# A change to a kernel

A Trainium2 kernel in Tile. Each change is traced through the code before it is run; then its result is given, and at the end why.

## The inputs

From the reference program:

~~~python
D_MODEL = 1024
BATCH = 1
SEQ = 1024
DEPTH = 1
N_MEM = 256
SB_HEADS = 8
SB_HEAD_DIM = 64
SB_WIDTH = SB_HEADS * SB_HEAD_DIM
ML_HEADS = 4
ML_HEAD_DIM = 128
ML_WIDTH = ML_HEADS * ML_HEAD_DIM
ML_CONV = 4
ML_CHUNK = 128
XA_HEADS = 4
XA_HEAD_DIM = 128
XA_WIDTH = XA_HEADS * XA_HEAD_DIM
N_BRANCH = 3
D_FF = 2816
FF_CONV = 3
Q_BLOCK = 128
EPS = 1e-6
IN_SIZES = (SB_WIDTH, SB_WIDTH, SB_WIDTH, ML_WIDTH, ML_WIDTH, ML_WIDTH, ML_WIDTH,
            ML_HEADS, ML_HEADS, XA_WIDTH, N_BRANCH * D_MODEL)
IN_TOTAL = sum(IN_SIZES)
kernel_name = 'stickbreak_mlstm_memxattn_convffn_hybrid'
_drawn_inputs = setup_inputs
def setup_inputs(seed: int = 0) -> dict:
    key = jax.random.key(seed)
    ks = jax.random.split(key, 24)
    def nrm(k, shape, scale):
        return jax.random.normal(k, shape, jnp.float32) * scale
    def gain(k, shape):
        return 1.0 + 0.02 * jax.random.normal(k, shape, jnp.float32)
    return {
        'x': nrm(ks[0], (BATCH, SEQ, D_MODEL), 1.0),
        'mem': nrm(ks[1], (BATCH, N_MEM, D_MODEL), 1.0),
        'g_mix': gain(ks[2], (DEPTH, D_MODEL)),
        'w_in': nrm(ks[3], (DEPTH, D_MODEL, IN_TOTAL), D_MODEL ** -0.5),
        'ml_conv_w': nrm(ks[4], (DEPTH, ML_CONV, 2 * ML_WIDTH), ML_CONV ** -0.5),
        'ml_conv_b': nrm(ks[5], (DEPTH, 2 * ML_WIDTH), 0.01),
        'ml_b_i': nrm(ks[6], (DEPTH, ML_HEADS), 0.1),
        'ml_b_f': jnp.linspace(3.0, 6.0, ML_HEADS, dtype=jnp.float32)[None, :] + nrm(ks[7], (DEPTH, ML_HEADS), 0.1),
        'ml_g_out': gain(ks[8], (DEPTH, ML_HEADS, ML_HEAD_DIM)),
        'g_mem': gain(ks[9], (DEPTH, D_MODEL)),
        'w_mem_kv': nrm(ks[10], (DEPTH, D_MODEL, 2 * XA_WIDTH), D_MODEL ** -0.5),
        'xa_g_q': gain(ks[11], (DEPTH, XA_HEAD_DIM)),
        'xa_g_k': gain(ks[12], (DEPTH, XA_HEAD_DIM)),
        'w_sb_out': nrm(ks[13], (DEPTH, SB_WIDTH, D_MODEL), SB_WIDTH ** -0.5),
        'w_ml_out': nrm(ks[14], (DEPTH, ML_WIDTH, D_MODEL), ML_WIDTH ** -0.5),
        'w_xa_out': nrm(ks[15], (DEPTH, XA_WIDTH, D_MODEL), XA_WIDTH ** -0.5),
        'w_o': nrm(ks[16], (DEPTH, D_MODEL, D_MODEL), D_MODEL ** -0.5),
        'g_ffn': gain(ks[17], (DEPTH, D_MODEL)),
        'w_up': nrm(ks[18], (DEPTH, D_MODEL, 2 * D_FF), D_MODEL ** -0.5),
        'ff_conv_w': nrm(ks[19], (DEPTH, FF_CONV, 2 * D_FF), FF_CONV ** -0.5),
        'ff_conv_b': nrm(ks[20], (DEPTH, 2 * D_FF), 0.01),
        'w_down': nrm(ks[21], (DEPTH, D_FF, D_MODEL), D_FF ** -0.5),
    }
def setup_inputs(seed=0):
    import zlib
    import numpy as np
    out = dict(_drawn_inputs(seed))
    spreads = {}
    factors = {'g_mix': 4.01,
     'ml_conv_b': 64.0,
     'ml_b_i': 200.0,
     'ml_g_out': 96.2,
     'g_mem': 8.0,
     'xa_g_q': 8.0,
     'xa_g_k': 8.0,
     'g_ffn': 13.711,
     'ff_conv_b': 27.327}
    for name, (base, spread) in spreads.items():
        noise = np.random.default_rng([zlib.crc32(name.encode()), seed]).standard_normal(out[name].shape)
        drawn = base * np.exp(spread * noise) if base else spread * noise
        out[name] = __import__('jax').numpy.asarray(drawn.astype(out[name].dtype))
    for name, factor in factors.items():
        out[name] = (out[name] * factor).astype(out[name].dtype)
    return out
~~~

## The kernel

This version passes the check below.

~~~python
import math
from contextlib import ExitStack
import concourse.bass as bass
import concourse.tile as tile
from concourse import mybir
from concourse.masks import make_identity
from concourse._compat import with_exitstack
F32 = mybir.dt.float32
F32R = mybir.dt.float32r
AF = mybir.ActivationFunctionType
ALU = mybir.AluOpType
AX = mybir.AxisListType
PSUM = bass.MemoryType.PSUM
DRAM = bass.MemoryType.DRAM
P = 128
D = 1024
S = 1024
HALF = 512
KT = D // P
NMEM = 256
SBH, SBD = 8, 64
MLH, MLD = 4, 128
XAH, XAD = 4, 128
DFF = 2816
NF = DFF // P
NCH = S // P
EPS = 1e-6
NEG = -1.0
C_GMIX, C_GMEM, C_GFFN, C_CW, C_CB, C_GOUT, C_GQ, C_GK, C_FW, C_FB, C_BI, C_BF, C_END = (
    0, 8, 16, 24, 56, 64, 68, 69, 70, 202, 246, 247, 248)
T_SBQ, T_SBK, T_MLQ, T_MLK, T_MLO, T_XAQ, T_GATE = 0, 4, 8, 12, 16, 20, 24
@with_exitstack
def tile_hybrid_layer(ctx: ExitStack, tc: tile.TileContext, xT, memT, vecs, w_t, w_n, w_kv, w_if,
                      w_br, w_o, w_up, w_dn, outT):
    nc = tc.nc
    const = ctx.enter_context(tc.tile_pool(name="const", bufs=1))
    sb = ctx.enter_context(tc.tile_pool(name="sb", bufs=1))
    ps = ctx.enter_context(tc.tile_pool(name="ps", bufs=2, space=PSUM))
    dr = ctx.enter_context(tc.tile_pool(name="dr", bufs=1, space=DRAM))
    uid = [0]
    def nm(s):
        uid[0] += 1
        return f"{s}_{uid[0]}"
    BUFS = {"h": 16, "pg": 16, "sf": 4, "xk": 1, "xv": 1, "raw": 2, "whi": 2, "wlo": 2, "hf": 8,
            "mw": 8, "sm": 24}
    def T(shape, tag, dt=F32, bufs=None):
        return sb.tile(shape, dt, tag=tag, name=nm(tag), bufs=bufs or BUFS[tag])
    def page(tag="pg", dt=F32):
        return T([P, S], tag, dt)
    def half(dt=F32):
        return T([P, HALF], "hf", dt)
    def small(n, p=P):
        return T([p, n], "sm")
    def bank(tag):
        return ps.tile([P, HALF], F32, tag=tag, name=nm("ps_" + tag), bufs=2)
    def dtile(shape, name):
        return dr.tile(shape, F32, tag=name, name=name)
    def hs(h):
        return slice(h * HALF, (h + 1) * HALF)
    def ts(t):
        return slice(t * P, (t + 1) * P)
    ident = const.tile([P, P], F32, tag="ident", name="ident")
    make_identity(nc, ident)
    ones = const.tile([P, P], F32, tag="ones", name="ones")
    nc.vector.memset(ones, 1.0)
    nhalf = const.tile([P, 8], F32, tag="nhalf", name="nhalf")
    nc.vector.memset(nhalf, -0.5)
    vec = const.tile([P, C_END], F32, tag="vec", name="vec")
    def col(i, n=1):
        return vec[:, i:i + n]
    def split(src, hi, lo, eng=None):
        nc.scalar.activation(hi, src, AF.Copy)
        (eng or nc.vector).tensor_sub(lo, src, hi.bitcast(F32))
    def wsplit(src, tag=None):
        raw = T([P, S], "raw")
        nc.sync.dma_start(raw, src)
        hi = T([P, S], tag or "whi", F32R)
        lo = T([P, S], tag or "wlo", F32R)
        split(raw, hi, lo)
        return hi, lo
    def mm3(out, lh, ll, rh, rl, start, stop):
        nc.tensor.matmul(out, lh, rh, start=start, stop=False)
        nc.tensor.matmul(out, lh, rl, start=False, stop=False)
        nc.tensor.matmul(out, ll, rh, start=False, stop=stop)
    def rstd_cols(ps_cols, n, width):
        c = small(8)[:, :n]
        nc.vector.tensor_scalar(c, ps_cols, 1.0 / width, EPS, op0=ALU.mult, op1=ALU.add)
        r = small(8)[:, :n]
        nc.gpsimd.tensor_tensor(r, c, nhalf[:, :n], op=ALU.pow)
        return r
    def rstd_rows(acc, n):
        nt = n // P
        pc = bank("tr")
        for t in range(nt):
            nc.tensor.matmul(pc[:, t:t + 1], acc[:, ts(t)], ones[:, :1], start=True, stop=True)
        r = rstd_cols(pc[:, :nt], nt, D)
        dg = half()
        for t in range(nt):
            nc.vector.tensor_scalar(dg[:, ts(t)], ident, r[:, t:t + 1], None, op0=ALU.mult)
        pb = bank("tr")
        nc.tensor.matmul(pb[:, :n], ones, dg[:, :n], start=True, stop=True)
        return pb[:, :n]
    def norm_split(src, g, rows, hi, lo):
        n = src.shape[-1]
        t = half()[:, :n]
        nc.vector.scalar_tensor_tensor(t, src, g, rows, op0=ALU.mult, op1=ALU.mult)
        split(t, hi, lo)
    nc.sync.dma_start(vec, vecs)
    mraw = [page() for _ in range(2)]
    for i in range(2):
        nc.sync.dma_start(mraw[i].rearrange("p (k m) -> p k m", k=4),
                          memT[4 * i:4 * i + 4].rearrange("k p m -> p k m"))
    msq = [page() for _ in range(2)]
    for i in range(2):
        nc.scalar.activation(msq[i], mraw[i], AF.Square)
    nc.vector.tensor_add(msq[0], msq[0], msq[1])
    nc.vector.tensor_add(msq[0][:, :512], msq[0][:, :512], msq[0][:, 512:])
    nc.vector.tensor_add(msq[0][:, :256], msq[0][:, :256], msq[0][:, 256:512])
    mrow = rstd_rows(msq[0][:, :NMEM], NMEM)
    mh = [page(dt=F32R) for _ in range(2)]
    ml = [page(dt=F32R) for _ in range(2)]
    for k in range(KT):
        c = slice((k % 4) * NMEM, (k % 4 + 1) * NMEM)
        norm_split(mraw[k // 4][:, c], col(C_GMEM + k), mrow, mh[k // 4][:, c], ml[k // 4][:, c])
    gqk = const.tile([P, 1], F32, tag="gqk", name="gqk")
    nc.vector.tensor_mul(gqk, col(C_GQ), col(C_GK))
    xk = T([P, XAH, NMEM], "xk", bufs=1)
    xv = T([P, 2, XAH * XAD], "xv", bufs=1)
    for which in range(2):
        pm = [bank("pj") for _ in range(2)]
        for b in range(4):
            wh, wl = wsplit(w_kv[which, b])
            for m in range(2):
                for kk in range(2):
                    k = 2 * b + kk
                    c = slice((k % 4) * NMEM + m * P, (k % 4) * NMEM + (m + 1) * P)
                    mm3(pm[m], mh[k // 4][:, c], ml[k // 4][:, c], wh[:, hs(kk)], wl[:, hs(kk)],
                        k == 0, k == KT - 1)
        for m in range(2):
            if which == 1:
                nc.scalar.activation(xv[:, m, :], pm[m], AF.Copy)
                continue
            ss = small(8)
            junk = half()
            for h in range(XAH):
                nc.scalar.activation(junk[:, ts(h)], pm[m][:, ts(h)], AF.Square,
                                     accum_out=ss[:, h:h + 1])
            r = rstd_cols(ss[:, :XAH], XAH, XAD)
            kn = half()
            for h in range(XAH):
                nc.vector.tensor_scalar(kn[:, ts(h)], pm[m][:, ts(h)], r[:, h:h + 1], None, op0=ALU.mult)
            pt = bank("tr")
            for h in range(XAH):
                nc.tensor.transpose(pt[:, ts(h)], kn[:, ts(h)], ident)
            nc.vector.tensor_scalar(xk[:, :, ts(m)], pt.rearrange("p (h m) -> p h m", h=XAH),
                                    gqk, None, op0=ALU.mult)
    hh = [page("h", F32R) for _ in range(KT)]
    hl = [page("h", F32R) for _ in range(KT)]
    for h in (1, 0):
        xr = []
        for i in range(4):
            t = page()
            nc.sync.dma_start(t.rearrange("p (k r) -> p k r", k=2),
                              xT[2 * i:2 * i + 2, :, hs(h)].rearrange("k p r -> p k r"))
            xr.append(t)
        acc = page()
        nc.scalar.activation(acc, xr[0], AF.Square)
        for i in range(1, 4):
            sq = page()
            nc.scalar.activation(sq, xr[i], AF.Square)
            nc.vector.tensor_add(acc, acc, sq)
        nc.vector.tensor_add(acc[:, :HALF], acc[:, :HALF], acc[:, HALF:])
        rows = rstd_rows(acc[:, :HALF], HALF)
        for k in range(KT):
            norm_split(xr[k // 2][:, hs(k % 2)], col(C_GMIX + k), rows, hh[k][:, hs(h)], hl[k][:, hs(h)])
    def proj(src, rh, rl, consume, halves=(1, 0), tag="pj"):
        wh, wl = wsplit(src)
        for h in halves:
            p = bank(tag() if callable(tag) else tag)
            for k in range(KT):
                mm3(p, wh[:, ts(k)], wl[:, ts(k)], rh[k][:, hs(h)], rl[k][:, hs(h)], k == 0, k == KT - 1)
            consume(h, p)
    def proj_in(i, consume):
        proj(w_t[i], hh, hl, consume)
    def proj_nat(which, consume):
        ws = [wsplit(w_n[which, b], "pg") for b in range(4)]
        for t in range(NCH - 1, -1, -1):
            p = bank("pj")
            for k in range(KT):
                wh, wl = ws[k // 2]
                mm3(p, hh[k][:, ts(t)], hl[k][:, ts(t)], wh[:, hs(k % 2)], wl[:, hs(k % 2)],
                    k == 0, k == KT - 1)
            consume(t, p)
    def sb_qk(p):
        qs = [page(dt=F32R) for _ in range(2)]
        ks = [page(dt=F32R) for _ in range(2)]
        kl = page(dt=F32R)
        A, B = slice(0, 64), slice(64, 128)
        def eq(h, b):
            c = hs(h)
            nc.scalar.activation(qs[0][A, c], b[A], AF.Copy)
            nc.scalar.activation(qs[1][B, c], b[B], AF.Copy)
            nc.vector.tensor_sub(qs[0][B, c], b[A], qs[0][A, c].bitcast(F32))
            nc.vector.tensor_sub(qs[1][A, c], b[B], qs[1][B, c].bitcast(F32))
        def ek(h, b):
            c = hs(h)
            nc.scalar.activation(ks[0][A, c], b[A], AF.Copy)
            nc.scalar.activation(ks[1][B, c], b[B], AF.Copy)
            nc.scalar.activation(ks[0][B, c], b[A], AF.Copy)
            nc.scalar.activation(ks[1][A, c], b[B], AF.Copy)
            nc.vector.tensor_sub(kl[A, c], b[A], ks[0][A, c].bitcast(F32))
            nc.vector.tensor_sub(kl[B, c], b[B], ks[1][B, c].bitcast(F32))
        proj_in(T_SBQ + p, eq)
        proj_in(T_SBK + p, ek)
        return qs, ks, kl
    y_d = [dtile([4, P, S], f"y{b}_d") for b in range(3)]
    def store_y(b, j, h, src_ps):
        t = half()
        nc.scalar.activation(t, src_ps, AF.Copy)
        nc.sync.dma_start(y_d[b][j, :, hs(h)], t)
    def sb_attn(p, st):
        qs, ks, kl = st
        pv = None
        for rb in range(NCH - 1, -1, -1):
            n = (NCH - rb) * P
            nb = n // P
            if rb % 4 == 3:
                pv = bank("pv")
            sg, F = [], []
            for a in range(2):
                g, f = page("sf"), page("sf")
                for o in range(0, n, HALF):
                    w = min(HALF, n - o)
                    z = bank("z")
                    c = slice(rb * P + o, rb * P + o + w)
                    nc.tensor.matmul(z[:, :w], qs[a][:, ts(rb)], ks[a][:, c], start=True, stop=False)
                    q = slice(64 * a, 64 * a + 64)
                    nc.tensor.matmul(z[:, :w], qs[a][q, ts(rb)], kl[q, c], start=False, stop=True)
                    nc.scalar.activation(f[:, o:o + w], z[:, :w], AF.Sigmoid, scale=-0.125)
                    nc.scalar.activation(g[:, o:o + w], z[:, :w], AF.Sigmoid, scale=0.125)
                nc.gpsimd.affine_select(out=f[:, :P], in_=f[:, :P], pattern=[[1, P]], compare_op=ALU.is_gt,
                                        fill=1.0, base=0, channel_multiplier=-1)
                nc.gpsimd.affine_select(out=g[:, :P], in_=g[:, :P], pattern=[[1, P]], compare_op=ALU.is_gt,
                                        fill=0.0, base=0, channel_multiplier=-1)
                nc.vector.tensor_tensor_scan(f[:, :n], f[:, :n], f[:, :n], 1.0, op0=ALU.mult, op1=ALU.bypass)
                nc.vector.tensor_mul(g[:, 1:n], g[:, 1:n], f[:, 0:n - 1])
                sg.append(g)
            for o in range(0, nb, 4):
                m = min(4, nb - o)
                wt = []
                for a in range(2):
                    pt = bank("tr")
                    for j in range(m):
                        nc.tensor.transpose(pt[:, ts(j)], sg[a][:, ts(o + j)], ident)
                    t = half()
                    nc.scalar.activation(t[:, :m * P], pt[:, :m * P], AF.Copy)
                    wt.append(t)
                for j in range(m):
                    s = rb + o + j
                    for a in range(2):
                        nc.tensor.matmul(
                            pv[64 * a:64 * a + 64, ts(rb % 4)],
                            sbv[s // 2][:, s % 2, (2 * p + a) * 64:(2 * p + a + 1) * 64],
                            wt[a][:, ts(j)], start=(o + j == 0), stop=(o + j == nb - 1))
            if rb % 4 == 0:
                store_y(0, p, rb // 4, pv)
    st = sb_qk(0)
    sbv = [T([P, 2, HALF], "pg") for _ in range(4)]
    def ev_sbv(t, p):
        nc.scalar.activation(sbv[t // 2][:, t % 2, :], p, AF.Copy)
    proj_nat(0, ev_sbv)
    wraw = T([P, KT, 8], "hf")
    nc.sync.dma_start(wraw, w_if.rearrange("p (k n) -> p k n", n=8))
    wif = T([P, KT, P], "pg", F32R)
    nc.vector.memset(wif.bitcast(F32), 0.0)
    for g in range(2):
        src = wraw[:, :, 4 * g:4 * g + 4]
        hi = wif[:, :, 32 * g:32 * g + 4]
        nc.scalar.activation(hi, src, AF.Copy)
        nc.vector.tensor_sub(wif[:, :, 64 + 32 * g:68 + 32 * g], src, hi.bitcast(F32))
    if_d = dtile([2, MLH, S], "if_d")
    for h in (1, 0):
        p = bank("pj")
        for k in range(KT):
            nc.tensor.matmul(p[:100], wif[:, k, :100], hh[k][:, hs(h)], start=(k == 0), stop=False)
            nc.tensor.matmul(p[:100], wif[:, k, :100], hl[k][:, hs(h)], start=False, stop=(k == KT - 1))
        for g in range(2):
            a, b = half(), half()
            nc.scalar.activation(a[:MLH], p[64 + 32 * g:68 + 32 * g], AF.Copy)
            nc.vector.scalar_tensor_tensor(b[:MLH], p[32 * g:32 * g + 4], vec[:MLH, C_BI + g:C_BI + g + 1],
                                           a[:MLH], op0=ALU.add, op1=ALU.add)
            nc.sync.dma_start(if_d[g, :, hs(h)], b[:MLH])
    R = NCH * MLH
    def rows_tile():
        return T([R, P], "mw")
    gi, gf = rows_tile(), rows_tile()
    for g, t in ((0, gi), (1, gf)):
        nc.sync.dma_start(t, if_d[g].rearrange("h (c t) -> c h t", t=P))
    e = rows_tile()
    nc.scalar.activation(e, gf, AF.Abs)
    nc.scalar.activation(e, e, AF.Exp, scale=-1.0)
    u = rows_tile()
    nc.vector.tensor_scalar(u, e, 1.0, None, op0=ALU.add)
    lu = rows_tile()
    nc.scalar.activation(lu, u, AF.Ln)
    nc.vector.scalar_tensor_tensor(e, u, 1.0, e, op0=ALU.subtract, op1=ALU.subtract)
    nc.vector.reciprocal(u, u)
    nc.vector.tensor_mul(e, e, u)
    nc.vector.tensor_sub(lu, lu, e)
    bcur = rows_tile()
    nc.vector.scalar_tensor_tensor(bcur, gf, 0.0, lu, op0=ALU.min, op1=ALU.subtract)
    def suffix(cur, op):
        s = 1
        while s < P:
            nxt = rows_tile()
            nc.vector.tensor_tensor(nxt[:, :P - s], cur[:, :P - s], cur[:, s:], op=op)
            nc.vector.tensor_copy(nxt[:, P - s:], cur[:, P - s:])
            cur = nxt
            s *= 2
        return cur
    bcum = suffix(bcur, ALU.add)
    ga = T([R, P], "ga", bufs=1)
    nc.vector.tensor_sub(ga, gi, bcum)
    amax = suffix(ga, ALU.max)
    bl_d = dtile([2, R], "bl_d")
    nc.sync.dma_start(bl_d[0].rearrange("(r o) -> r o", o=1), bcum[:, 0:1])
    nc.sync.dma_start(bl_d[1].rearrange("(r o) -> r o", o=1), amax[:, 0:1])
    last = small(16, MLH)
    for g in range(2):
        nc.sync.dma_start(last[:, 8 * g:8 * g + 8].rearrange("h (c o) -> h c o", o=1),
                          bl_d[g].rearrange("(c h o) -> h c o", h=MLH, o=1))
    mp = small(8, MLH)
    nc.vector.memset(mp, 0.0)
    for c in range(NCH - 1, 0, -1):
        nc.vector.tensor_scalar(mp[:, c - 1:c], mp[:, c:c + 1], last[:, 8 + c:9 + c], last[:, c:c + 1],
                                op0=ALU.max, op1=ALU.add)
    mp_d = dtile([NCH, MLH], "mp_d")
    nc.sync.dma_start(mp_d.rearrange("c (h o) -> h c o", o=1), mp.rearrange("h (c o) -> h c o", o=1))
    mprev = small(1, R)
    nc.sync.dma_start(mprev, mp_d.rearrange("c (h o) -> (c h) o", o=1))
    gm = T([R, P], "gm", bufs=1)
    nc.vector.tensor_scalar(gm, amax, mprev, -1.0, op0=ALU.max, op1=ALU.mult)
    ge = rows_tile()
    nc.scalar.activation(ge, gm, AF.Exp, bias=mprev)
    gw = rows_tile()
    nc.scalar.activation(gw, ga, AF.Exp, bias=gm[:, 0:1])
    gfl = rows_tile()
    nc.vector.tensor_sub(gfl, gm, bcum)
    nc.scalar.activation(gfl, gfl, AF.Exp)
    me_d = dtile([2, R, P], "me_d")
    nc.sync.dma_start(me_d[0], gm)
    nc.sync.dma_start(me_d[1], ge)
    pt = bank("tr")
    for i, t in enumerate((ga, gw, gfl)):
        nc.tensor.transpose(pt[:, i * R:(i + 1) * R], t, ident[:R, :R])
    cols = const.tile([P, 3, R], F32, tag="cols", name="cols")
    nc.vector.tensor_copy(cols.rearrange("p a r -> p (a r)"), pt[:, :3 * R])
    for p in range(4):
        sb_attn(p, st)
        if p < 3:
            st = sb_qk(p + 1)
    KAP = (0.5, 0.5 / math.sqrt(MLD))
    cw = const.tile([P, 40], F32, tag="cw", name="cw")
    for g in range(2):
        for a, b, n in ((0, C_CW, 16), (32, C_CB, 4)):
            nc.vector.tensor_scalar(cw[:, a + g * n:a + (g + 1) * n], col(b + g * n, n), KAP[g], None,
                                    op0=ALU.mult)
    def conv(h, p, taps, bias, out, halo):
        n = len(taps)
        nc.scalar.activation(out, p, AF.Identity, bias=bias, scale=taps[0])
        for s in range(1, n):
            nc.vector.scalar_tensor_tensor(out[:, :HALF - s], p[:, s:], taps[s], out[:, :HALF - s],
                                           op0=ALU.mult, op1=ALU.add)
        if h == 1:
            nc.vector.tensor_copy(halo[:, :n - 1], p[:, :n - 1])
        else:
            for s in range(1, n):
                nc.vector.scalar_tensor_tensor(out[:, HALF - s:], halo[:, :s], taps[s], out[:, HALF - s:],
                                               op0=ALU.mult, op1=ALU.add)
    def ml_qk(i):
        out = page()
        g = i // 4
        halo = small(4)
        taps = [cw[:, 4 * i + 3 - s:4 * i + 4 - s] for s in range(4)]
        def ev(h, p):
            y, th = half(), half()
            conv(h, p, taps, cw[:, 32 + i:33 + i], y, halo)
            nc.scalar.activation(th, y, AF.Tanh, scale=0.5 / KAP[g])
            nc.vector.scalar_tensor_tensor(out[:, hs(h)], th, 1.0, y, op0=ALU.add, op1=ALU.mult)
        proj_in(T_MLQ + i, ev)
        return out
    def ml_o(j):
        out = page("sf")
        def ev(h, p):
            c = hs(h)
            nc.scalar.activation(out[:, c], p, AF.Tanh, scale=0.5)
            nc.vector.tensor_scalar(out[:, c], out[:, c], 1.0, 0.5, op0=ALU.add, op1=ALU.mult)
        proj_in(T_MLO + j, ev)
        return out
    def ml_chunk(g, c, q, k, o, state):
        hd = (2 * g, 2 * g + 1)
        me = T([P, 2, 2, P], "hf")
        for i in range(2):
            nc.sync.dma_start(me[:, i].rearrange("p h t -> p (h t)"),
                              me_d[i, 4 * c + 2 * g:4 * c + 2 * g + 2].rearrange("h t -> (h t)")
                              .partition_broadcast(P))
        nc.gpsimd.affine_select(out=me[:, 0], in_=me[:, 0], pattern=[[0, 2], [-1, P]], compare_op=ALU.is_ge,
                                fill=-1e30, base=0, channel_multiplier=1)
        dt_ = T([P, 2, P], "mw")
        qt = T([P, 2, P], "mw")
        for i, h in enumerate(hd):
            r = 4 * c + h
            nc.scalar.activation(dt_[:, i], me[:, 0, i], AF.Exp, bias=cols[:, 0, r:r + 1])
            nc.gpsimd.tensor_mul(qt[:, i], q[i][:, ts(c)], me[:, 1, i])
        pz = bank("z")
        for i in range(2):
            nc.tensor.matmul(pz[:, ts(i)], k[i][:, ts(c)], q[i][:, ts(c)], start=True, stop=True)
        nc.vector.tensor_mul(dt_.rearrange("p h t -> p (h t)"), dt_.rearrange("p h t -> p (h t)"), pz[:, :2 * P])
        vx = vext[c // 2]
        pn = bank("pv")
        first = state[0] is None
        for i, h in enumerate(hd):
            o_ = pn[:, i * 129:(i + 1) * 129]
            if not first:
                nc.tensor.matmul(o_, qt[:, i], state[0][:, i], start=True, stop=False)
            nc.tensor.matmul(o_, dt_[:, i], vx[:, c % 2, h], start=first, stop=True)
        if c > 0:
            kw = T([P, 2, P], "mw")
            pk = bank("tr")
            for i, h in enumerate(hd):
                nc.tensor.transpose(pk[:, ts(i)], k[i][:, ts(c)], ident)
            for i, h in enumerate(hd):
                r = 4 * c + h
                nc.vector.tensor_scalar(kw[:, i], pk[:, ts(i)], cols[:, 1, r:r + 1], None, op0=ALU.mult)
            pst = bank("z")
            for i, h in enumerate(hd):
                nc.tensor.matmul(pst[:, i * 129:(i + 1) * 129], kw[:, i], vx[:, c % 2, h], start=True, stop=True)
            new = T([P, 2, 129], "mst", bufs=2)
            for i in range(2):
                s_ = pst[:, i * 129:(i + 1) * 129]
                if first:
                    nc.vector.tensor_copy(new[:, i], s_)
                else:
                    nc.vector.scalar_tensor_tensor(new[:, i], state[0][:, i], me[:, 1, i, 0:1], s_,
                                                   op0=ALU.mult, op1=ALU.add)
            state[0] = new
        pn2 = pn[:, :258].rearrange("p (h v) -> p h v", h=2)
        rd = small(2)
        r0 = 4 * c + 2 * g
        nc.vector.scalar_tensor_tensor(rd, pn2[:, :, 128], -1.0, cols[:, 2, r0:r0 + 2],
                                       op0=ALU.mult, op1=ALU.max)
        nc.vector.tensor_tensor(rd, rd, pn2[:, :, 128], op=ALU.max)
        nc.vector.reciprocal(rd, rd)
        ss = small(2)
        yn = T([P, 2, P], "mw")
        for i in range(2):
            nc.scalar.activation(yn[:, i], pn2[:, i, :P], AF.Square, scale=rd[:, i:i + 1],
                                 accum_out=ss[:, i:i + 1])
        rr = rstd_cols(ss, 2, MLD)
        for i in range(2):
            nc.vector.tensor_scalar(yn[:, i], pn2[:, i, :P], rd[:, i:i + 1], rr[:, i:i + 1],
                                    op0=ALU.mult, op1=ALU.mult)
        py = bank("tr")
        for i in range(2):
            nc.tensor.transpose(py[:, ts(i)], yn[:, i], ident)
        for i, h in enumerate(hd):
            nc.vector.scalar_tensor_tensor(o[i][:, ts(c)], py[:, ts(i)], col(C_GOUT + h), o[i][:, ts(c)],
                                           op0=ALU.mult, op1=ALU.mult)
    def ml_group_in(g):
        q = [ml_qk(2 * g + i) for i in range(2)]
        k = [ml_qk(4 + 2 * g + i) for i in range(2)]
        return q, k
    def ml_group(g, q, k, o):
        state = [None]
        for c in range(NCH - 1, -1, -1):
            ml_chunk(g, c, q, k, o, state)
        for i in range(2):
            nc.sync.dma_start(y_d[1][2 * g + i], o[i])
    qk = ml_group_in(0)
    vext = [T([P, 2, MLH, 129], "pg") for _ in range(4)]
    for t in vext:
        nc.vector.memset(t[:, :, :, 128:129], 1.0)
    def ev_v(t, p):
        nc.scalar.activation(vext[t // 2][:, t % 2, :, :P], p.rearrange("p (h v) -> p h v", h=MLH), AF.Copy)
    proj_nat(1, ev_v)
    o0 = [ml_o(i) for i in range(2)]
    ml_group(0, *qk, o0)
    qk = ml_group_in(1)
    o1 = [ml_o(2 + i) for i in range(2)]
    def xa_q(h):
        out = page()
        pc = bank("pv")
        def ev(hf, p):
            nc.scalar.activation(out[:, hs(hf)], p, AF.Copy)
            sq = half()
            nc.scalar.activation(sq, p, AF.Square)
            for t in range(4):
                nc.tensor.matmul(pc[:, 4 * hf + t:4 * hf + t + 1], sq[:, ts(t)], ones[:, :1],
                                 start=True, stop=True)
        proj_in(T_XAQ + h, ev)
        r = rstd_cols(pc[:, :8], 8, XAD)
        rs = small(8)
        nc.vector.tensor_scalar(rs, r, 1.0 / math.sqrt(XAD), None, op0=ALU.mult)
        return out, rs
    def xa_attn(h, q, rs):
        for hf in (1, 0):
            pts = [bank("tr") for _ in range(2)]
            for t2 in range(2):
                z = bank("z")
                t0 = 4 * hf + 2 * t2
                for i in range(2):
                    nc.tensor.matmul(z[:, i * NMEM:(i + 1) * NMEM], q[:, ts(t0 + i)], xk[:, h, :],
                                     start=True, stop=True)
                mx, sm = small(2), small(2)
                nc.vector.reduce_max(mx, z.rearrange("p (t m) -> p t m", t=2), axis=AX.X)
                nc.vector.scalar_tensor_tensor(mx, mx, -1.0, rs[:, t0:t0 + 2], op0=ALU.mult, op1=ALU.mult)
                pr = half()
                for i in range(2):
                    c = slice(i * NMEM, (i + 1) * NMEM)
                    nc.scalar.activation(pr[:, c], z[:, c], AF.Exp, bias=mx[:, i:i + 1],
                                         scale=rs[:, t0 + i:t0 + i + 1], accum_out=sm[:, i:i + 1])
                nc.vector.reciprocal(sm, sm)
                for i in range(2):
                    c = slice(i * NMEM, (i + 1) * NMEM)
                    nc.vector.tensor_scalar(pr[:, c], pr[:, c], sm[:, i:i + 1], None, op0=ALU.mult)
                for i in range(2):
                    for m in range(2):
                        nc.tensor.transpose(pts[m][:, ts(2 * t2 + i)],
                                            pr[:, i * NMEM + m * P:i * NMEM + (m + 1) * P], ident)
            pv = bank("pv")
            for m in range(2):
                pT = half()
                nc.scalar.activation(pT, pts[m], AF.Copy)
                nc.tensor.matmul(pv, xv[:, m, ts(h)], pT, start=(m == 0), stop=(m == 1))
            store_y(2, h, hf, pv)
    ml_group(1, *qk, o1)
    for h in range(XAH):
        xa_attn(h, *xa_q(h))
    NG = 12
    gate_d = dtile([NG, P, S], "gate_d")
    def gate(i, store):
        th = {}
        def ev(h, p):
            th[h] = half()
            nc.scalar.activation(th[h], p, AF.Tanh, scale=0.5)
            if store:
                nc.sync.dma_start(gate_d[i, :, hs(h)], th[h])
        proj_in(T_GATE + i, ev)
        return th
    for i in range(NG):
        gate(i, True)
    merged = [page() for _ in range(KT)]
    def get_gate(i):
        if i >= NG:
            return gate(i, False)
        th = {}
        for h in (1, 0):
            th[h] = half()
            nc.sync.dma_start(th[h], gate_d[i, :, hs(h)])
        return th
    ths = {0: get_gate(0)}
    for i in range(3 * KT):
        b, n = i // KT, i % KT
        if i + 1 < 3 * KT:
            ths[i + 1] = get_gate(i + 1)
        if n == 0:
            ys = [wsplit(y_d[b][j], "pg") for j in range(4)]
        if n % 2 == 0:
            wh, wl = wsplit(w_br[b, n // 2])
        th = ths.pop(i)
        for h in (1, 0):
            p = bank("pj")
            for j in range(4):
                c = slice(((n % 2) * 4 + j) * P, ((n % 2) * 4 + j + 1) * P)
                mm3(p, wh[:, c], wl[:, c], ys[j][0][:, hs(h)], ys[j][1][:, hs(h)], j == 0, j == 3)
            dst = merged[n][:, hs(h)]
            if b == 0:
                nc.vector.scalar_tensor_tensor(dst, th[h], 1.0, p, op0=ALU.add, op1=ALU.mult)
            else:
                nc.vector.scalar_tensor_tensor(th[h], th[h], 1.0, p, op0=ALU.add, op1=ALU.mult)
                nc.vector.tensor_add(dst, dst, th[h])
    m_hi = [page("h", F32R) for _ in range(KT)]
    m_lo = [page("h", F32R) for _ in range(KT)]
    for h in (1, 0):
        for n in range(KT):
            split(merged[n][:, hs(h)], m_hi[n][:, hs(h)], m_lo[n][:, hs(h)])
    x1_d = dtile([KT, P, S], "x1_d")
    h2h = [page(dt=F32R) for _ in range(KT)]
    h2l = [page(dt=F32R) for _ in range(KT)]
    for h in (1, 0):
        x1p, x1s = [], []
        acc = half()
        def ev(d):
            def f(h, p):
                xr = half()
                nc.sync.dma_start(xr, xT[d, :, hs(h)])
                if d % 2 == 0:
                    x1p.append(page("sf"))
                x1 = x1p[d // 2][:, hs(d % 2)]
                nc.vector.scalar_tensor_tensor(x1, p, 0.5, xr, op0=ALU.mult, op1=ALU.add)
                nc.sync.dma_start(x1_d[d, :, hs(h)], x1)
                x1s.append(x1)
                if d == 0:
                    nc.scalar.activation(acc, x1, AF.Square)
                else:
                    nc.scalar.activation(xr, x1, AF.Square)
                    nc.vector.tensor_add(acc, acc, xr)
            return f
        for d in range(KT):
            proj(w_o[d], m_hi, m_lo, ev(d), halves=(h,))
        rows = rstd_rows(acc, HALF)
        for k in range(KT):
            norm_split(x1s[k], col(C_GFFN + k), rows, h2h[k][:, hs(h)], h2l[k][:, hs(h)])
    cyc = [0]
    def any_bank():
        cyc[0] += 1
        return ("pj", "z", "tr", "pv")[cyc[0] % 4]
    def ffn_up(f):
        ys = {}
        act = page("h" if f < 16 else ("sf" if f < 20 else ("xk" if f < 21 else "xv")))
        for g in range(2):
            i = g * NF + f
            halo = small(4)
            taps = [col(C_FW + 3 * i + 2 - s) for s in range(3)]
            def ev(h, p):
                y = half()
                conv(h, p, taps, col(C_FB + i), y, halo)
                if g == 0:
                    ys[h] = y
                else:
                    nc.scalar.activation(y, y, AF.Silu)
                    nc.vector.tensor_mul(act[:, hs(h)], y, ys[h])
            proj(w_up[i], h2h, h2l, ev, tag=any_bank)
        return act
    acts = [ffn_up(f) for f in range(NF)]
    for dh in range(2):
        pb = [bank(t) for _ in range(2) for t in ("pj", "z", "tr", "pv")]
        for f2 in range(NF // 2):
            wh, wl = wsplit(w_dn[dh, f2])
            for ff in range(2):
                f = 2 * f2 + ff
                ah, al = page(dt=F32R), page(dt=F32R)
                split(acts[f], ah, al)
                for d in range(4):
                    c = slice(ff * HALF + d * P, ff * HALF + (d + 1) * P)
                    for h in range(2):
                        mm3(pb[2 * d + h], wh[:, c], wl[:, c], ah[:, hs(h)], al[:, hs(h)], f == 0, f == NF - 1)
        for d in range(4):
            for h in range(2):
                dd = 4 * dh + d
                t = half()
                nc.sync.dma_start(t, x1_d[dd, :, hs(h)])
                nc.vector.tensor_add(t, t, pb[2 * d + h])
                nc.sync.dma_start(outT[dd, :, hs(h)], t)
def _lay_out(inp):
    import numpy as np
    f = {k: np.asarray(v) for k, v in inp.items()}
    def tiles(w):
        n = w.shape[1] // P
        return w.reshape(KT, P, n, P).transpose(2, 1, 0, 3).reshape(n, P, KT * P)
    def wide(w):
        return w.reshape(4, 2, P, HALF).transpose(0, 2, 1, 3).reshape(4, P, 2 * HALF)
    def cols(v):
        return v.reshape(-1, P).T
    a = {}
    a["xT"] = f["x"][0][::-1].T.reshape(KT, P, S)
    a["memT"] = f["mem"][0].T.reshape(KT, P, NMEM)
    w = f["w_in"][0]
    o = [0]
    for n in (512, 512, 512, 512, 512, 512, 512, 4, 4, 512, 3072):
        o.append(o[-1] + n)
    sbq, sbk, sbv, mlq, mlk, mlv, mlo, mli, mlf, xaq, gate = (w[:, o[i]:o[i + 1]] for i in range(11))
    a["w_t"] = np.concatenate([tiles(t) for t in (sbq, sbk, mlq, mlk, mlo, xaq, gate)])
    a["w_n"] = np.stack([wide(sbv), wide(mlv)])
    kv = f["w_mem_kv"][0]
    a["w_kv"] = np.stack([wide(kv[:, :512]), wide(kv[:, 512:])])
    a["w_if"] = np.concatenate([mli, mlf], axis=1).reshape(KT, P, 8).transpose(1, 0, 2).reshape(P, KT * 8)
    a["w_br"] = np.stack([
        f[n][0].reshape(4, P, 4, 2, P).transpose(2, 1, 3, 0, 4).reshape(4, P, S)
        for n in ("w_sb_out", "w_ml_out", "w_xa_out")])
    a["w_o"] = tiles(f["w_o"][0])
    a["w_up"] = tiles(f["w_up"][0])
    a["w_dn"] = f["w_down"][0].reshape(NF // 2, 2, P, 2, HALF).transpose(3, 0, 2, 1, 4).reshape(2, NF // 2, P, S)
    z = np.zeros((P, C_END), np.float32)
    z[:, C_GMIX:C_GMIX + 8] = cols(f["g_mix"][0])
    z[:, C_GMEM:C_GMEM + 8] = cols(f["g_mem"][0])
    z[:, C_GFFN:C_GFFN + 8] = cols(f["g_ffn"][0])
    z[:, C_CW:C_CW + 32] = f["ml_conv_w"][0].T.reshape(8, P, 4).transpose(1, 0, 2).reshape(P, 32)
    z[:, C_CB:C_CB + 8] = cols(f["ml_conv_b"][0])
    z[:, C_GOUT:C_GOUT + 4] = f["ml_g_out"][0].T
    z[:, C_GQ] = f["xa_g_q"][0]
    z[:, C_GK] = f["xa_g_k"][0]
    z[:, C_FW:C_FW + 132] = f["ff_conv_w"][0].T.reshape(44, P, 3).transpose(1, 0, 2).reshape(P, 132)
    z[:, C_FB:C_FB + 44] = cols(f["ff_conv_b"][0])
    z[:MLH, C_BI] = f["ml_b_i"][0]
    z[:MLH, C_BF] = f["ml_b_f"][0]
    a["vecs"] = z
    return {k: np.ascontiguousarray(v) for k, v in a.items()}
_ARGS = ("xT", "memT", "vecs", "w_t", "w_n", "w_kv", "w_if", "w_br", "w_o", "w_up", "w_dn")
def kernel(**inputs):
    import numpy as np
    import concourse.bacc as bacc
    from concourse.bass_utils import run_bass_kernel_spmd
    nc = bacc.Bacc("TRN2", target_bir_lowering=False, num_devices=1)
    laid = _lay_out(inputs)
    arrays, args = {}, []
    for name in _ARGS:
        v = laid[name]
        arrays[f"in_{name}_dram"] = v
        args.append(nc.dram_tensor(f"in_{name}_dram", v.shape, mybir.dt.from_np(v.dtype), kind="ExternalInput").ap())
    args.append(nc.dram_tensor("out_0_dram", (KT, P, S), F32, kind="ExternalOutput").ap())
    with tile.TileContext(nc) as tc:
        tile_hybrid_layer(tc, *args)
    r = run_bass_kernel_spmd(nc, [arrays], core_ids=[0])
    o = r.results[0]["out_0_dram"].reshape(D, S)
    return np.ascontiguousarray(o.T[::-1])[None]
~~~

## The check

Each version is built for the chip and then run in the instruction-level simulator with its race detector on. The run must end, and the outputs must be finite and agree with the reference within bounds. A version can fail by a data race, a semaphore race, a deadlock, NaN or inf, wrong values, a read of memory that it has not written, or a refusal by the build. The simulator fills memory that was never written with NaN and refuses most reads of bytes that still belong to an earlier tile. Tile gives a tile its slot at its first write; tiles of one tag take their slots in the order in which the code first writes them, while other ready work may be reordered; a deadlock over slots is found when the kernel is built. The race detector takes semaphore waits and drains, with what follows from them, as order. Queue order serves between TensorE's matmuls and transposes, except in the row-tile case below; on another engine it does not order a compute instruction's write after an earlier compute instruction's read, whatever the distance. It also counts as data races, when nothing orders them, two engines on one PSUM bank and 32-partition quadrant, reads included; two matmuls from different row tiles of one tiling mode into one bank and quadrant; and two Pool instructions in which different Q7 cores both read or both write the same 16 partitions, the cores being counted from each operand's start partition. A wait on an engine's compute instruction covers its earlier compute instructions. Most reads of SBUF or PSUM bytes last written under another tensor's name are refused, padding included.

## Change 1, to the kernel above

~~~diff
--- before.py
+++ after.py
@@ -25,6 +25,7 @@
 NF = DFF // P
 NCH = S // P
 EPS = 1e-6
+NG = 12
 NEG = -1.0
 C_GMIX, C_GMEM, C_GFFN, C_CW, C_CB, C_GOUT, C_GQ, C_GK, C_FW, C_FB, C_BI, C_BF, C_END = (
     0, 8, 16, 24, 56, 64, 68, 69, 70, 202, 246, 247, 248)
@@ -41,14 +42,16 @@
     def nm(s):
         uid[0] += 1
         return f"{s}_{uid[0]}"
-    BUFS = {"h": 16, "pg": 16, "sf": 4, "xk": 1, "xv": 1, "raw": 2, "whi": 2, "wlo": 2, "hf": 8,
-            "mw": 8, "sm": 24}
+    BUFS = {"h": 16, "pg": 16, "sf": 8, "xk": 1, "xv": 1, "raw": 2, "whi": 2, "wlo": 2, "hf": 8,
+            "mw": 8, "sm": 22}
     def T(shape, tag, dt=F32, bufs=None):
         return sb.tile(shape, dt, tag=tag, name=nm(tag), bufs=bufs or BUFS[tag])
     def page(tag="pg", dt=F32):
         return T([P, S], tag, dt)
     def half(dt=F32):
         return T([P, HALF], "hf", dt)
+    def sf(n=HALF):
+        return T([P, n], "sf")
     def small(n, p=P):
         return T([p, n], "sm")
     def bank(tag):
@@ -222,38 +225,42 @@
         qs, ks, kl = st
         pv = None
         for rb in range(NCH - 1, -1, -1):
-            n = (NCH - rb) * P
-            nb = n // P
+            nb = NCH - rb
             if rb % 4 == 3:
                 pv = bank("pv")
-            sg, F = [], []
-            for a in range(2):
-                g, f = page("sf"), page("sf")
-                for o in range(0, n, HALF):
-                    w = min(HALF, n - o)
-                    z = bank("z")
-                    c = slice(rb * P + o, rb * P + o + w)
-                    nc.tensor.matmul(z[:, :w], qs[a][:, ts(rb)], ks[a][:, c], start=True, stop=False)
-                    q = slice(64 * a, 64 * a + 64)
-                    nc.tensor.matmul(z[:, :w], qs[a][q, ts(rb)], kl[q, c], start=False, stop=True)
-                    nc.scalar.activation(f[:, o:o + w], z[:, :w], AF.Sigmoid, scale=-0.125)
-                    nc.scalar.activation(g[:, o:o + w], z[:, :w], AF.Sigmoid, scale=0.125)
-                nc.gpsimd.affine_select(out=f[:, :P], in_=f[:, :P], pattern=[[1, P]], compare_op=ALU.is_gt,
-                                        fill=1.0, base=0, channel_multiplier=-1)
-                nc.gpsimd.affine_select(out=g[:, :P], in_=g[:, :P], pattern=[[1, P]], compare_op=ALU.is_gt,
-                                        fill=0.0, base=0, channel_multiplier=-1)
-                nc.vector.tensor_tensor_scan(f[:, :n], f[:, :n], f[:, :n], 1.0, op0=ALU.mult, op1=ALU.bypass)
-                nc.vector.tensor_mul(g[:, 1:n], g[:, 1:n], f[:, 0:n - 1])
-                sg.append(g)
+            prev = [None, None]
             for o in range(0, nb, 4):
                 m = min(4, nb - o)
+                w = m * P
+                c = slice((rb + o) * P, (rb + o) * P + w)
                 wt = []
                 for a in range(2):
+                    q = slice(64 * a, 64 * a + 64)
+                    g, f = sf(), sf(HALF + 1)
+                    z = bank("z")
+                    nc.tensor.matmul(z[:, :w], qs[a][:, ts(rb)], ks[a][:, c], start=True, stop=False)
+                    nc.tensor.matmul(z[:, :w], qs[a][q, ts(rb)], kl[q, c], start=False, stop=True)
+                    nc.scalar.activation(f[:, 1:w + 1], z[:, :w], AF.Sigmoid, scale=-0.125)
+                    nc.scalar.activation(g[:, :w], z[:, :w], AF.Sigmoid, scale=0.125)
+                    if o == 0:
+                        nc.gpsimd.affine_select(out=f[:, 1:P + 1], in_=f[:, 1:P + 1], pattern=[[1, P]],
+                                                compare_op=ALU.is_gt, fill=1.0, base=0, channel_multiplier=-1)
+                        nc.gpsimd.affine_select(out=g[:, :P], in_=g[:, :P], pattern=[[1, P]],
+                                                compare_op=ALU.is_gt, fill=0.0, base=0, channel_multiplier=-1)
+                        nc.vector.memset(f[:, 0:1], 1.0)
+                        init = 1.0
+                    else:
+                        nc.vector.tensor_copy(f[:, 0:1], prev[a])
+                        init = f[:, 0:1]
+                    nc.vector.tensor_tensor_scan(f[:, 1:w + 1], f[:, 1:w + 1], f[:, 1:w + 1], init,
+                                                 op0=ALU.mult, op1=ALU.bypass)
+                    nc.vector.tensor_mul(g[:, :w], g[:, :w], f[:, 0:w])
+                    prev[a] = f[:, w:w + 1]
                     pt = bank("tr")
                     for j in range(m):
-                        nc.tensor.transpose(pt[:, ts(j)], sg[a][:, ts(o + j)], ident)
+                        nc.tensor.transpose(pt[:, ts(j)], g[:, ts(j)], ident)
                     t = half()
-                    nc.scalar.activation(t[:, :m * P], pt[:, :m * P], AF.Copy)
+                    nc.scalar.activation(t[:, :w], pt[:, :w], AF.Copy)
                     wt.append(t)
                 for j in range(m):
                     s = rb + o + j
@@ -390,11 +397,11 @@
         proj_in(T_MLQ + i, ev)
         return out
     def ml_o(j):
-        out = page("sf")
+        out = {}
         def ev(h, p):
-            c = hs(h)
-            nc.scalar.activation(out[:, c], p, AF.Tanh, scale=0.5)
-            nc.vector.tensor_scalar(out[:, c], out[:, c], 1.0, 0.5, op0=ALU.add, op1=ALU.mult)
+            out[h] = sf()
+            nc.scalar.activation(out[h], p, AF.Tanh, scale=0.5)
+            nc.vector.tensor_scalar(out[h], out[h], 1.0, 0.5, op0=ALU.add, op1=ALU.mult)
         proj_in(T_MLO + j, ev)
         return out
     def ml_chunk(g, c, q, k, o, state):
@@ -435,13 +442,13 @@
             pst = bank("z")
             for i, h in enumerate(hd):
                 nc.tensor.matmul(pst[:, i * 129:(i + 1) * 129], kw[:, i], vx[:, c % 2, h], start=True, stop=True)
-            new = T([P, 2, 129], "mst", bufs=2)
+            new = T([P, 2, 129], "mst", bufs=2) if first else state[0]
             for i in range(2):
                 s_ = pst[:, i * 129:(i + 1) * 129]
                 if first:
                     nc.vector.tensor_copy(new[:, i], s_)
                 else:
-                    nc.vector.scalar_tensor_tensor(new[:, i], state[0][:, i], me[:, 1, i, 0:1], s_,
+                    nc.vector.scalar_tensor_tensor(new[:, i], new[:, i], me[:, 1, i, 0:1], s_,
                                                    op0=ALU.mult, op1=ALU.add)
             state[0] = new
         pn2 = pn[:, :258].rearrange("p (h v) -> p h v", h=2)
@@ -464,29 +471,27 @@
         for i in range(2):
             nc.tensor.transpose(py[:, ts(i)], yn[:, i], ident)
         for i, h in enumerate(hd):
-            nc.vector.scalar_tensor_tensor(o[i][:, ts(c)], py[:, ts(i)], col(C_GOUT + h), o[i][:, ts(c)],
-                                           op0=ALU.mult, op1=ALU.mult)
+            oc = o[i][c // 4][:, ts(c % 4)]
+            nc.vector.scalar_tensor_tensor(oc, py[:, ts(i)], col(C_GOUT + h), oc, op0=ALU.mult, op1=ALU.mult)
+            if c % 4 == 0:
+                nc.sync.dma_start(y_d[1][h, :, hs(c // 4)], o[i][c // 4])
     def ml_group_in(g):
         q = [ml_qk(2 * g + i) for i in range(2)]
         k = [ml_qk(4 + 2 * g + i) for i in range(2)]
         return q, k
-    def ml_group(g, q, k, o):
-        state = [None]
-        for c in range(NCH - 1, -1, -1):
-            ml_chunk(g, c, q, k, o, state)
-        for i in range(2):
-            nc.sync.dma_start(y_d[1][2 * g + i], o[i])
-    qk = ml_group_in(0)
+    qk = [ml_group_in(0)]
     vext = [T([P, 2, MLH, 129], "pg") for _ in range(4)]
     for t in vext:
         nc.vector.memset(t[:, :, :, 128:129], 1.0)
     def ev_v(t, p):
         nc.scalar.activation(vext[t // 2][:, t % 2, :, :P], p.rearrange("p (h v) -> p h v", h=MLH), AF.Copy)
     proj_nat(1, ev_v)
-    o0 = [ml_o(i) for i in range(2)]
-    ml_group(0, *qk, o0)
-    qk = ml_group_in(1)
-    o1 = [ml_o(2 + i) for i in range(2)]
+    qk.append(ml_group_in(1))
+    og = [ml_o(i) for i in range(4)]
+    state = [[None], [None]]
+    for c in range(NCH - 1, -1, -1):
+        for g in range(2):
+            ml_chunk(g, c, *qk[g], og[2 * g:2 * g + 2], state[g])
     def xa_q(h):
         out = page()
         pc = bank("pv")
@@ -533,36 +538,36 @@
                 nc.scalar.activation(pT, pts[m], AF.Copy)
                 nc.tensor.matmul(pv, xv[:, m, ts(h)], pT, start=(m == 0), stop=(m == 1))
             store_y(2, h, hf, pv)
-    ml_group(1, *qk, o1)
+    qx = [xa_q(h) for h in range(XAH)]
     for h in range(XAH):
-        xa_attn(h, *xa_q(h))
-    NG = 12
-    gate_d = dtile([NG, P, S], "gate_d")
+        xa_attn(h, *qx[h])
+    EARLY = [i for i in range(3 * KT) if i < NG + 2 and i not in (KT, KT + 1)]
+    gate_d = dtile([len(EARLY), P, S], "gate_d")
     def gate(i, store):
         th = {}
         def ev(h, p):
             th[h] = half()
             nc.scalar.activation(th[h], p, AF.Tanh, scale=0.5)
             if store:
-                nc.sync.dma_start(gate_d[i, :, hs(h)], th[h])
+                nc.sync.dma_start(gate_d[EARLY.index(i), :, hs(h)], th[h])
         proj_in(T_GATE + i, ev)
         return th
-    for i in range(NG):
+    for i in EARLY:
         gate(i, True)
     merged = [page() for _ in range(KT)]
     def get_gate(i):
-        if i >= NG:
+        if i not in EARLY:
             return gate(i, False)
         th = {}
         for h in (1, 0):
             th[h] = half()
-            nc.sync.dma_start(th[h], gate_d[i, :, hs(h)])
+            nc.sync.dma_start(th[h], gate_d[EARLY.index(i), :, hs(h)])
         return th
-    ths = {0: get_gate(0)}
+    ths = {i: get_gate(i) for i in range(2)}
     for i in range(3 * KT):
         b, n = i // KT, i % KT
-        if i + 1 < 3 * KT:
-            ths[i + 1] = get_gate(i + 1)
+        if i + 2 < 3 * KT:
+            ths[i + 2] = get_gate(i + 2)
         if n == 0:
             ys = [wsplit(y_d[b][j], "pg") for j in range(4)]
         if n % 2 == 0:
@@ -587,6 +592,10 @@
     x1_d = dtile([KT, P, S], "x1_d")
     h2h = [page(dt=F32R) for _ in range(KT)]
     h2l = [page(dt=F32R) for _ in range(KT)]
+    def h2_norm(h, acc, x1s):
+        rows = rstd_rows(acc, HALF)
+        for k in range(KT):
+            norm_split(x1s[k], col(C_GFFN + k), rows, h2h[k][:, hs(h)], h2l[k][:, hs(h)])
     for h in (1, 0):
         x1p, x1s = [], []
         acc = half()
@@ -594,9 +603,12 @@
             def f(h, p):
                 xr = half()
                 nc.sync.dma_start(xr, xT[d, :, hs(h)])
-                if d % 2 == 0:
-                    x1p.append(page("sf"))
-                x1 = x1p[d // 2][:, hs(d % 2)]
+                if h == 0 and d < 4:
+                    if d % 2 == 0:
+                        x1p.append(page(("xk", "xv")[d // 2]))
+                    x1 = x1p[-1][:, hs(d % 2)]
+                else:
+                    x1 = sf()
                 nc.vector.scalar_tensor_tensor(x1, p, 0.5, xr, op0=ALU.mult, op1=ALU.add)
                 nc.sync.dma_start(x1_d[d, :, hs(h)], x1)
                 x1s.append(x1)
@@ -608,16 +620,21 @@
             return f
         for d in range(KT):
             proj(w_o[d], m_hi, m_lo, ev(d), halves=(h,))
-        rows = rstd_rows(acc, HALF)
-        for k in range(KT):
-            norm_split(x1s[k], col(C_GFFN + k), rows, h2h[k][:, hs(h)], h2l[k][:, hs(h)])
+            if h == 0 and d == 2:
+                h2_norm(1, *kept)
+        kept = (acc, x1s)
+    h2_norm(0, *kept)
     cyc = [0]
     def any_bank():
         cyc[0] += 1
         return ("pj", "z", "tr", "pv")[cyc[0] % 4]
     def ffn_up(f):
         ys = {}
-        act = page("h" if f < 16 else ("sf" if f < 20 else ("xk" if f < 21 else "xv")))
+        if f < 16 or f >= 20:
+            act = page("h" if f < 16 else ("xk" if f < 21 else "xv"))
+            act = [act[:, hs(0)], act[:, hs(1)]]
+        else:
+            act = [sf(), sf()]
         for g in range(2):
             i = g * NF + f
             halo = small(4)
@@ -629,7 +646,7 @@
                     ys[h] = y
                 else:
                     nc.scalar.activation(y, y, AF.Silu)
-                    nc.vector.tensor_mul(act[:, hs(h)], y, ys[h])
+                    nc.vector.tensor_mul(act[h], y, ys[h])
             proj(w_up[i], h2h, h2l, ev, tag=any_bank)
         return act
     acts = [ffn_up(f) for f in range(NF)]
@@ -640,7 +657,8 @@
             for ff in range(2):
                 f = 2 * f2 + ff
                 ah, al = page(dt=F32R), page(dt=F32R)
-                split(acts[f], ah, al)
+                for h in range(2):
+                    split(acts[f][h], ah[:, hs(h)], al[:, hs(h)])
                 for d in range(4):
                     c = slice(ff * HALF + d * P, ff * HALF + (d + 1) * P)
                     for h in range(2):
~~~

### Trace

1. The hunks, in order.
- `NG = 12` moves to module level.
- `BUFS`: "sf" 4 to 8, "sm" 24 to 22; new `sf(n)` of shape [P, n].
- `sb_attn`: scores, scan and transposes run per block of up to 4 key tiles; `f` is `sf(HALF + 1)`, with the carry in `prev`.
- `ml_o` returns two `sf()` halves per head.
- `ml_chunk`: state updated in place in "mst"; output stored per half.
- Both mLSTM groups are interleaved; `qk[1]` and all of `og` are made first.
- All four `xa_q` run before any `xa_attn`.
- `EARLY` gate list, gate prefetch depth 2 on "hf".
- `h2_norm(1)` deferred into the h=0 loop; `x1` sits in "sf", "xk", "xv".
- `ffn_up` acts as half pairs; the `split` is per half.

2. SBUF space, bytes per partition. "sf" is sized by `sf(HALF + 1)`: 2052 bytes, padded to 2080, times 8 is 16640 against 16384 before, +256. "sm": the largest tile `small(16, MLH)` is 64 bytes, two fewer slots, -128. Sum: h 65536, pg 16 x 4128 (`vext`, 2·4·129·4) = 66048, sf 16640, xk 4096, xv 4096, raw/whi/wlo 24576, hf 16384, mw 4096, sm 1408, ga 512, gm 512, mst 2 x 1056 = 2112; subtotal 206016. const: ident 512, ones 512, nhalf 32, vec 992, gqk 32, cols 384, cw 160 = 2624. Total 208640. The Trainium skill, SBUF — State Buffer, gives about 208 KiB usable, 212992 bytes. It fits with about 4 KiB over.

3. `sb_attn` values. rb=7: nb=1, w=128; `f[:,0]=1`, columns 1..128 hold the masked sigmoids, the scan starts at 1.0, and `g[:, :w] * f[:, 0:w]` multiplies g[j] by the product up to j-1, as before. rb=0: block o=0 has w=512, `prev[a] = f[:, 512:513]`; block o=4 copies it to column 0 and uses it as `init`. Every column 0..w is written before the multiply. `init = f[:, 0:1]` is an fp32 SBUF pointer scalar from partition 0, like the other inputs. "sf": f0,g0,f1,g1 then four more is 8 tiles; the f tiles of block 0 live only until the copy in block 1, inside 8 slots. The `pv` group has `start=(o + j == 0)`; heads a=0 and a=1 write different quadrants, and the matmuls in between go to "z" and "tr" banks. The values and the accumulation hold.

4. "pg" in the mLSTM part. Live after `qk[0]`: 4; `vext` 4; `proj_nat` takes 8 more, 16 in all, released after its matmuls. Then `qk[1]` 4, so 12 live. `sbv` and the `sb_qk` pages are freed by `sb_attn`, which needs nothing later. `og` takes 4 x 2 = 8 "sf" slots exactly; `ml_chunk` takes no "sf". c=7..4 use `o[i][1]`, stored at c=4 into `hs(1)`; c=3..0 use `o[i][0]`, stored at c=0. All four heads of `y_d[1]` are written in full.

5. "mst". Two allocations, one per group at c=7, bufs=2. At c=6 the matmul `qt[:, i], state[0][:, i]` is traced before the in-place update, so Tile orders the write after that read; at c=0 no update is made. The value equals the old copy form. "pv" `pn` is taken and consumed within each chunk call.

6. "sm" with four `xa_q`. Each call takes c, r, rs: 12 tiles, 4 long-lived. Each `xa_attn` takes 8 short-lived `mx`, `sm`. The slots come from a free pool, so 4 held plus a few transient stay well under 22. `qx` holds 4 "pg" pages. No shortage arises.

7. `EARLY` = 0..7, 10..13, twelve entries, matching `gate_d`. Gates 8, 9 and 14..23 are computed in the loop. Prologue: gates 0, 1 loaded, 4 "hf". Each trip holds up to 6 "hf" (th of i, i+1, i+2), below 8; b>0 updates `th[h]` in place.

8. Does the deeper prefetch starve "whi"/"wlo" (2 slots each)? On even n, `wh, wl = wsplit(w_br[b, n // 2])` is held through trip n+1. On trip i even, the order is gate(i+2) weights, then w_br; on trip i+1, gate(i+3) weights. Trip 6: G8 written, then W(0,3). W(0,2) was last read on trip 5, so G8 and W(0,3) fit once it frees. Trip 7: G9 needs a slot: G8 frees after its matmuls, which need a "pj" bank; the Tanh after them needs an "hf" slot for th. On trip 6 th6, th7 are live plus th8: 6. On trip 7 th7, th8, th9 are live: 6. G9 proceeds without W(0,3) being released.

9. "pj" order, 2 banks. Trip 7: G9 h1, G9 h0, then branch banks. G9's banks free after the Tanh, which needs "hf" for th9; th6 was released by trip 6, which precedes. No cycle forms.

10. `ys` on "pg". `merged` 8 plus `ys` 8 = 16. At i=8 the new `ys` needs the old, last read on trip 7; "raw" order on trip 8 puts `ys` after G9's raw, and gate 10 is a plain load. At i=16, G18 precedes `ys` in "raw" and depends on trips before 16 only. All `merged` pages get slots once `qx`, `vext`, `qk` are freed, which depend on nothing later. The chain is acyclic.

11. The `w_o` loop. h=1: `acc` (hf), eight `x1 = sf()`, all 8 slots. h=0: d=0,1 in an "xk" page, d=2,3 in an "xv" page, `x1p[-1]` correct; old `xk`, `xv` were last read in `xa_attn`. After d=2, `h2_norm(1, *kept)` uses h=1's `acc`, `x1s`, since `kept` is reassigned only after the loop. d=4..7 take "sf" slots freed by the `norm_split` reads, which are traced earlier. `h2h`, `h2l` need 16 "pg": `merged` is freed by the splits, `ys` after trip 23. "hf": two `acc`, `xr`, `dg`, `t`, under 8. `rows` sits in "tr", unused by `proj` with tag "pj". The closure `f` reads `acc` at trace time, the h=0 tile. Each `x1` is written before it is squared and stored.

12. `ffn_up`. f=16..19 take 8 "sf" halves, `act[1]` written before `act[0]`; the four h=0 `x1` tiles are freed by `h2_norm(0)`, which precedes all up-projections. f=20, 21 take "xk", "xv", freed by the same norm. "h" takes 16 acts after `m_hi`, `m_lo`. The per-half `split` writes both halves of `ah`, `al` before `mm3` reads them.

13. Weighing. No certain fault was found. Several tags run at exact capacity ("sf" 8 of 8, "pg" 16 of 16, "mst" 2 of 2), so a slot deadlock is the possible failure, ahead of space. The riskiest new access is `x1 = sf()` at h=0, d=4, closed by `if h == 0 and d == 2: h2_norm(1, *kept)`, which releases the slots first. The forecast is a pass.

Verdict before the run: it passes the check (chance of passing: 66 in 100).

### Result

The version passed the check.

## Why change 1 passed

A near version deadlocked:

~~~text
DeadlockException: Deadlock detected!
Tile pg_842_4195 (needed by I-4197, InstActivation from kernel.py::75) is waiting for a slot of tag 'pg' of pool 'sb' (bufs=16); all of that tag's slots are held by pg_743_3549, pg_754_3627, pg_765_3705, pg_776_3783, pg_787_3861, pg_798_3939, pg_809_4017, pg_820_4095, pg_831_4173, pg_832_4174, pg_833_4175, pg_834_4176, pg_836_4183, pg_837_4184, pg_839_4189, pg_840_4190.
Tile raw_855_4413 (needed by I-4414, InstDMACopy from kernel.py::79) is waiting for a slot of tag 'raw' of pool 'sb' (bufs=2); all of that tag's slots are held by raw_841_4193, raw_844_4199.
[cut]
~~~

From that version to this one:

~~~diff
--- before.py
+++ after.py
@@ -443,5 +443,5 @@
             for i, h in enumerate(hd):
                 nc.tensor.matmul(pst[:, i * 129:(i + 1) * 129], kw[:, i], vx[:, c % 2, h], start=True, stop=True)
-            new = T([P, 2, 129], "mst", bufs=2)
+            new = T([P, 2, 129], "mst", bufs=2) if first else state[0]
             for i in range(2):
                 s_ = pst[:, i * 129:(i + 1) * 129]
@@ -449,5 +449,5 @@
                     nc.vector.tensor_copy(new[:, i], s_)
                 else:
-                    nc.vector.scalar_tensor_tensor(new[:, i], state[0][:, i], me[:, 1, i, 0:1], s_,
+                    nc.vector.scalar_tensor_tensor(new[:, i], new[:, i], me[:, 1, i, 0:1], s_,
                                                    op0=ALU.mult, op1=ALU.add)
             state[0] = new
@@ -480,5 +480,5 @@
         k = [ml_qk(4 + 2 * g + i) for i in range(2)]
         return q, k
-    qk = [ml_group_in(g) for g in range(2)]
+    qk = [ml_group_in(0)]
     vext = [T([P, 2, MLH, 129], "pg") for _ in range(4)]
     for t in vext:
@@ -487,4 +487,5 @@
         nc.scalar.activation(vext[t // 2][:, t % 2, :, :P], p.rearrange("p (h v) -> p h v", h=MLH), AF.Copy)
     proj_nat(1, ev_v)
+    qk.append(ml_group_in(1))
     og = [ml_o(i) for i in range(4)]
     state = [[None], [None]]
~~~

The place that the message names is tag "pg" (bufs=16) during `proj_nat(1, ev_v)`. The deciding rule comes from the code and the message: a tile holds its slot from first write to last access, read or write, and the tag has 16 slots. `proj_nat` keeps eight weight pages, and each group over k = 0..7 needs all of them. With `qk = [ml_group_in(0)]` the count is 4 + 4 `vext` + 8 = 16. `qk.append(ml_group_in(1))` takes its four pages only after the weights are released.

The near version traced both groups first, 8 + 4 + 8 = 20. The names fit that count:
- pg_743 to pg_820 are eight tiles, 11 apart like the 11 allocations of one `ml_qk`.
- pg_831 to pg_834 are `vext`.
- pg_836, 837, 839 and 840 are the first two weight pairs.

pg_842, by the same numbering the third `hi` (allocated right after raw_841) and first written by the activation in `split`, finds no slot. The q/k pages free only in `ml_chunk`, which reads `vext`, which needs the missing weights. raw_841 and raw_844 stay unread, so raw_855 waits as a consequence. That deadlock was found at build and gave no program. The diff also changes "mst", which the printed part of the message does not name. With both groups interleaved, the near version's two states hold both slots (bufs=2), and the fresh tile at c=6 would need a third while it reads the old state. The in-place update removes that second shortage, which follows from the code and not from the printed lines.

Space is also tight: 212736 bytes against about 208 KiB (212992) in the Trainium skill, SBUF — State Buffer. A chip run of this version: not run.

The trace in hindsight. Step 4 decided it: 4 + 4 + 8 = 16 "pg" pages, with `qk[1]` afterwards, is the count the near version broke. Step 5 covered the other differing lines, two "mst" allocations for two slots. Step 13 named a different access as the riskiest.

Step 2 is false. "mw 4096" is 8192, since `T([P, 2, P], "mw")` is 1024 bytes with 8 slots. "subtotal 206016" is 210112, and "Total 208640" is 212736. "About 4 KiB over" is at most 256 bytes under about 208 KiB. The step also rested on an approximate limit and on the unprinted `make_identity` taking no space.

The pass settles step 13's doubts for this build: no slot deadlock on "sf", "pg" or "mst", and the space suffices.

To carry over. When a change moves producers of long-lived tiles ahead of a routine that needs several tiles of the same tag at once, count held plus needed tiles against `bufs` at that point. Size each tag by its largest tile when summing space.
